# A change to a kernel

A Trainium2 kernel in raw Bass. Each change is traced through the code before it is run; then its result is given, and at the end why.

## The inputs

From the reference program:

~~~python
D_MODEL = 1024
BATCH = 1
SEQ = 256
DEPTH = 2
CHUNK = 64
Q_BLOCK = 128
MEM_LEN = 256
A_HEADS = 8
A_HEAD_DIM = 64
A_LEFT_CHUNKS = 8
A_BAND = (A_LEFT_CHUNKS + 1) * CHUNK
A_REL_MIN = -(CHUNK - 1)
A_REL_MAX = 256
A_REL_SIZE = A_REL_MAX - A_REL_MIN + 1
B_HEADS = 8
B_Q_LORA = 384
B_KV_LORA = 256
B_NOPE = 64
B_ROPE = 32
B_V = 64
ROPE_BASE = 10000.0
C_HEADS = 8
C_HEAD_DIM = 64
N_BRANCHES = 3
BRANCH_WIDTH = 512
A_COLS = 3 * A_HEADS * A_HEAD_DIM
B_COLS = B_Q_LORA + B_KV_LORA + B_ROPE
C_COLS = 3 * C_HEADS * C_HEAD_DIM
GATE_COLS = N_BRANCHES * D_MODEL
IN_COLS = A_COLS + B_COLS + C_COLS + C_HEADS + GATE_COLS
XA_HEADS = 4
XA_HEAD_DIM = 128
FFN_HIDDEN = ((8 * D_MODEL // 3 + 255) // 256) * 256
LN_EPS = 1e-5
RMS_EPS = 1e-6
CTX_LEN = 256
GRID_W = 64
A_WIDTH = 512
A_GROUPS = 4
CHUNK_2 = 128
B_QK_DIM = 64
B_V_DIM = 2 * B_QK_DIM
B_WIDTH = B_HEADS * B_V_DIM
QK_COLS = 2 * B_HEADS * B_QK_DIM
ROPE_THETA = 10000.0
C_WIDTH = 512
CONV_W = 3
N_BRANCH = 3
A_U = 0
def setup_inputs(seed=0):
    out = dict(first_inputs(seed))
    for name, value in second_inputs(seed + 1).items():
        if name != "x":
            out[name + "_2"] = value
    return out
def setup_inputs(seed=0):
    import zlib
    import numpy as np
    out = dict(_drawn_inputs(seed))
    spreads = {}
    factors = {'b_gate': 8.0,
     'b_q_norm': 8.0,
     'b_kv_norm': 8.0,
     'norm1_g_2': 4.497,
     'norm2_g_2': 18.791,
     'sgu_ln_g_2': 49.944,
     'sgu_b_2': 49.648,
     'q_norm_g_2': 29.551,
     'k_norm_g_2': 34.774,
     'lam_q1_2': 3.299,
     'lam_k1_2': 200.0,
     'lam_q2_2': 6.346,
     'lam_k2_2': 200.0,
     'subln_g_2': 200.0,
     'ffn_conv_b_2': 20.447}
    for name, (base, spread) in spreads.items():
        noise = np.random.default_rng([zlib.crc32(name.encode()), seed]).standard_normal(out[name].shape)
        drawn = base * np.exp(spread * noise) if base else spread * noise
        out[name] = __import__('jax').numpy.asarray(drawn.astype(out[name].dtype))
    for name, factor in factors.items():
        out[name] = (out[name] * factor).astype(out[name].dtype)
    return out
~~~

## The kernel

This version passes the check below. Parts that the changes do not touch are left out, as marked.

~~~python
from collections import Counter
from contextlib import ExitStack
import numpy as np
import concourse.bass as bass
from concourse import mybir
F32, F32R, I32, BF16 = mybir.dt.float32, mybir.dt.float32r, mybir.dt.int32, mybir.dt.bfloat16
ALU, ACT, AX = mybir.AluOpType, mybir.ActivationFunctionType, mybir.AxisListType
P, D, T, L = 128, 1024, 256, 2
KD = D // P
CH = 512
SLOTS, RAWS, UNIT = 4, 7, 1024
FFN = 2816
NCH = FFN // 256
LN_EPS, RMS_EPS = 1e-5, 1e-6
ALPHA = (2 * L) ** 0.25
# ... lines 16 to 19 left out
QL, KVL, NH = 384, 256, 8
QK_COL, V_COL, CIN_COL, GATE2_COL = 1024, 3072, 4096, 5632
SW = 384
HEADS = 3 * NH
P1 = dict(ln_mix_g=0, ln_mix_b=8, ln_xa_g=16, ln_xa_b=24, ln_ffn_g=32, ln_ffn_b=40, q_norm=48, kv_norm=51, forget=53)
NP1 = 54
# ... lines 26 to 35 left out
GATES = 0
# ... lines 37 to 43 stand in the diff
Q2, K2, VL, VC, YB, MG, GB, S2 = 0, 8, 24, 32, 40, 48, 56, 64
# ... lines 45 to 55 left out
ADA_XA, ADA_LN_XA, ADA_LN_FFN = (6, 7), (8, 9), (10, 11)
HIDDEN = FFN // P
# ... lines 58 to 60 left out
        at = c // 2 * CH + c % 2 * P
# ... lines 62 to 72 left out
    for half in range(2):
# ... lines 74 to 77 left out
    units, plain, mixed = [], set(), []
# ... lines 79 to 103 left out
    def out(w, kn):
        wide(w, kn - 2)
        for half in range(2):
            unit(w, [(kn - 2, half * CH), (kn - 1, half * CH)], CH)
# ... lines 108 to 137 left out
        first = len(units)
        start = len(units)
        chunk(v["xa_w_kv"][l], 0)
        keys = len(units)
# ... lines 142 to 148 left out
        rows = units[late:]
# ... lines 150 to 197 left out
    for at in mixed:
# ... lines 199 to 204 left out
    def next(self, sem, n=1, view=""):
        self.seen[(sem.name, view)] += n
        return self.seen[(sem.name, view)]
    def ahead(self, sem, n=1, view=""):
        return self.seen[(sem.name, view)] + n
    def skip(self, sem, n=1, view=""):
        self.seen[(sem.name, view)] += n
def run(steps):
    for _ in steps:
        pass
def advance(steps, n):
    for _ in range(n):
        next(steps)
def build(nc, a, split, n_first):
# ... lines 219 to 221 left out
    with ExitStack() as ctx:
# ... lines 223 to 225 left out
        in_both = ctx.enter_context(nc.sbuf_tensor("in_both", [P, 2, KD * T], F32R))
        in_hi, in_lo = in_both[:, 0, :], in_both[:, 1, :]
        Z = sb("Z", 72 * T)
        br_hi, br_lo = sb("br_hi", 16 * T, F32R), sb("br_lo", 16 * T, F32R)
# ... lines 230 to 235 left out
        c1, c2 = sb("c1", NC1), sb("c2", NC2 + 4)
        rope_t = sb("rope_t", T)
        par1_all, par2_all = sb("par1_all", L * NP1), sb("par2_all", L * NP2)
# ... lines 239 to 241 left out
        small = sb("small", 256)
# ... lines 243 to 245 left out
        share = sb("share", 1)
        both_parts = sb("both_parts", NH, F32R, 64)
        forget_both = sb("forget_both", T, F32R, 64)[:, :]
        lin = ctx.enter_context(nc.psum_tensor("lin", [P, 2, 2 * CH], F32))
        aux = ctx.enter_context(nc.psum_tensor("aux", [P, 4, CH], F32))
        def sem(name):
            return ctx.enter_context(nc.semaphore(name))
        hi_ready = sem("hi_ready")
        lo_pool = sem("lo_pool")
        units_used = sem("units_used")
        x_ready = sem("x_ready")
        x_hi = sem("x_hi")
# ... lines 258 to 266 stand in the diff
        var_ready = sem("var_ready")
        std_ready = sem("std_ready")
        inverse_ready = sem("inverse_ready")
        inverse_wide = sem("inverse_wide")
        tiles_done = sem("tiles_done")
# ... lines 272 to 344 left out
        x_landed = [sem(f"x_landed{i}") for i in range(3)]
# ... lines 346 to 348 left out
        const2_landed = sem("const2_landed")
        par_landed = sem("par_landed")
# ... lines 351 to 356 left out
        lin_free = [sem(f"lin_free{i}") for i in range(2)]
        def zt(i, n=1):
            return Z[:, i * T:(i + n) * T]
        def three(ap, n):
            return ap.rearrange("p (n t) -> p n t", n=n)
        def over(ap, n, parts=P):
            return ap.unsqueeze(1).to_broadcast([parts, n, T])
        def half(h):
            return slice(h * 4 * T, (h + 1) * 4 * T)
        def lin_tile(p, j):
            return lin[:, p, j * T:(j + 1) * T]
# ... lines 368 to 408 left out
        def probs_tr(e):
# ... lines 410 to 416 stand in the diff
        def inverse_out(b):
            return aux[:, b, 0:T]
        shares, share_copy = aux[:, 0, T:2 * T], probs[:, 0:T]
        token_std, token_inverse = small[:, 48:50], small[:, 50:52]
# ... lines 421 to 430 stand in the diff
            return aux[:, (2, 3, 1)[k % 3], 0:T]
        block = ctx.enter_context(nc.Block())
# ... lines 433 to 444 stand in the diff
                    sp.wait_ge(lo_pool, order[freed] + 1)
                elif freed >= 0:
                    sp.wait_ge(mod_used, freed - order[freed] + 1)
                if i == n_first:
                    sp.dma_start(context, a["ctx_t"]).then_inc(ctx_landed, 16)
# ... lines 450 to 465 left out
        def _(pe):
# ... lines 467 to 471 left out
            def next_unit(whole=True):
                s = n[0]
                n[0] += 1
                if whole:
                    pe.wait_ge(hi_ready, s + 1)
                else:
                    pe.wait_ge(head_hi, 1)
                return whi[s % SLOTS], wlo[s % SLOTS], s + 1
            def low_part(unit):
                pe.wait_ge(lo_pool, unit)
# ... lines 482 to 533 left out
            def feature_chunk(*args, **kw):
                run(feature_units(*args, **kw))
            def token_product(out, xh, xl, wh, wl, start, stop):
                token_high(out, xh, xl, wh, start)
                return token_low(out, xh, wl, stop)
            def token_high(out, xh, xl, wh, start):
                pe.matmul(out, xh, wh, start=start, stop=False, skip_group_check=True)
                pe.matmul(out, xl, wh, start=False, stop=False, skip_group_check=True)
            def token_low(out, xh, wl, stop):
                return pe.matmul(out, xh, wl, start=False, stop=stop, skip_group_check=True)
# ... lines 544 to 582 left out
            def wide_unit(out, k, kn, src):
                xh, xl = src
                wh, wl, low = next_unit()
                for j in range(KD):
                    high_product(out(j), wh[:, j * P:(j + 1) * P], tile(xh, k), tile(xl, k), k == 0 and j % 2 == 0)
                low_part(low)
                for j in range(KD):
                    mm = low_product(out(j), wl[:, j * P:(j + 1) * P], tile(xh, k), k == kn - 1)
# ... lines 591 to 597 stand in the diff
                for c in range(4):
                    for i in range(2):
                        w = slice(i * CH + c * P, i * CH + (c + 1) * P)
# ... lines 601 to 634 stand in the diff
                    for k in (2 * q, 2 * q + 1):
                        rows = slice(32 * (k % 4), 32 * (k % 4) + 32)
                        mm = pe.matmul(shares[rows, :], ones[:, 0:32], zt(tiles + k), start=(k < 4), stop=(k >= 4), skip_group_check=True)
                if last == 4:
                    mm.then_inc(shares_done, 1)
            def token_var(b):
                pe.wait_ge(shares_ready, t.next(shares_ready))
                for tt in range(2):
                    mm = pe.matmul(square_sums(b)[:, tt:tt + 1], share_copy[:, tt * P:(tt + 1) * P], share[:, :],
                                   start=(tt == 0), stop=True, skip_group_check=True)
                mm.then_inc(var_ready, 1)
            def spread_inverse(b):
                pe.wait_ge(inverse_ready, t.next(inverse_ready))
                for tt in range(2):
                    mm = pe.transpose(inverse_out(b)[:, tt * P:(tt + 1) * P], token_inverse[:, tt:tt + 1].to_broadcast([P, P]), ident)
                mm.then_inc(inverse_wide, 1)
            def gate_up(p, after=()):
                pe.wait_ge(lin_free[p], t.next(lin_free[p]))
                for k0 in (0, KD // 2):
# ... lines 654 to 660 left out
                    for k, up, w in blocks:
                        mm = low_product(lin[:, p, up * CH:up * CH + T], wl[:, w], tile(in_hi, k), k == KD - 1)
# ... lines 663 to 672 stand in the diff
                        high_product(aux_tile(j), wh[:, j * P:(j + 1) * P], high, lower, c == 0 and j % 2 == 0)
# ... lines 674 to 676 left out
                    mm.then_inc(units_used, 1)
# ... lines 678 to 688 left out
                        down(c - FIRST_DOWN)
# ... lines 690 to 697 stand in the diff
                    j = 32 * (k % 4)
# ... lines 699 to 859 left out
            def first_layer(l, fill):
# ... lines 861 to 880 left out
                token_chunk(0, (br_hi, br_lo), kn=4, base=4)
# ... lines 882 to 901 stand in the diff
# ... lines 902 to 905 left out
                for h in range(4):
# ... lines 907 to 913 left out
# ... lines 914 to 959 stand in the diff
# ... lines 960 to 1083 left out
            def second_layer(kts, rotate, start, stored=False):
# ... lines 1085 to 1115 left out
                token_chunk(0)
# ... lines 1117 to 1123 stand in the diff
            pe.wait_ge(setup_done, t.next(setup_done))
# ... lines 1125 to 1142 left out
        def _(act):
            t = Count()
            n = [0]
            def hi_part():
                i = n[0]
                n[0] += 1
                if i < n_units and split[i]:
                    s = order[i]
                    act.wait_ge(landed[i % RAWS], 16 * (i // RAWS + 1))
                    act.wait_ge(units_used, s + 1)
                    act.activation(whi[s % SLOTS][:, :], raw[i % RAWS][:, :], ACT.Copy).then_inc(hi_ready, 1)
            def hi_parts(count):
                for _ in range(count):
                    hi_part()
# ... lines 1157 to 1166 left out
            def input_hi(dst, src):
                act.wait_ge(x_ready, t.next(x_ready))
                act.activation(dst, src, ACT.Copy).then_inc(x_hi, 1)
            def root(dst, src, done, scale, e):
                act.activation(dst, src, ACT.Sqrt, bias=eps[0:dst.shape[0], e:e + 1], scale=scale).then_inc(done, 1)
            def halves_hi(src):
                for h in range(2):
# ... lines 1174 to 1187 stand in the diff
            def latent_square(q):
                act.activation(zt(MG + 2 * q, 2), x[:, quarter(q)], ACT.Square).then_inc(sq_ready, 1)
# ... lines 1190 to 1290 left out
            def first_layer(l):
# ... lines 1292 to 1304 left out
                for p in range(PAIRS):
# ... lines 1306 to 1311 left out
                    advance(fill, BEFORE_PV[p])
# ... lines 1313 to 1341 stand in the diff
                last = l == L - 1
                if last:
                    act.wait_ge(ctx_landed, t.next(ctx_landed, 16))
                for q in range(4):
                    if last:
                        act.activation(zt(MG + 2 * q, 2), context[:, quarter(q)], ACT.Square).then_inc(ctx_sq, 1)
# ... lines 1348 to 1358 left out
            def memory_heads():
# ... lines 1360 to 1379 left out
                hi_part()
# ... lines 1381 to 1401 stand in the diff
                def first_tiles(units):
                    hi_parts(units)
                    if conv:
                        act.wait_ge(conv_out, t.next(conv_out))
                        src = zt(GB, 2)
# ... lines 1407 to 1512 left out
            def second_layer(l, x, kts, rotate, normed=None):
# ... lines 1514 to 1586 left out
                hi_parts(1)
# ... lines 1588 to 1602 stand in the diff
            act.drain()
# ... lines 1604 to 1606 left out
            act.wait_ge(par_landed, t.next(par_landed, 32))
# ... lines 1608 to 1644 left out
        def _(dve):
# ... lines 1646 to 1650 left out
            def tt_(dst, a0, b0, op):
                return dve.tensor_tensor(dst, a0, b0, op)
# ... lines 1653 to 1658 left out
            def lo_parts(count):
                run(units(count))
            def units_done():
                dve.wait_ge(units_used, order[n[0] - SLOTS] + SLOTS)
            def chunk_done(count):
                lo_parts(count)
                units_done()
            def par1(name, l, k=0, count=1):
                c = l * NP1 + P1[name] + k
                return par1_all[:, c:c + count]
# ... lines 1669 to 1671 left out
            def input_lo(dst, src, hi):
                dve.wait_ge(x_hi, t.next(x_hi))
                tt_(dst, src, hi.bitcast(F32), ALU.subtract).then_inc(inputs_ready, 1)
            def half_lo(h, src):
                input_lo(in_lo[:, half(h)], src[:, half(h)], in_hi[:, half(h)])
            def split_halves(src, scale=None, shift=None):
                for h in range(2):
# ... lines 1679 to 1685 left out
                    settle().then_inc(x_ready, 1)
                half_lo(1, src)
            def quarters_done(first):
                dve.wait_ge(tiles_done, t.next(tiles_done))
                yield first
# ... lines 1691 to 1742 stand in the diff
                return tt_(mods_all[:, rows:rows + 2 * count].rearrange("p (t s) -> p t s", s=2), src.rearrange("p (t s) -> p t s", s=2),
                           par2("ada_b", l, tile, count).unsqueeze(2).to_broadcast([P, count, 2]), ALU.add)
            def unit_bias(l, c):
                modulation_bias(l, 4 * c, lin[:, 1, CH:CH + 16], 8).then_inc(lin_free[1], 1)
# ... lines 1747 to 1899 left out
            def first_layer(l):
# ... lines 1901 to 1929 left out
                for d in range(2):
# ... lines 1931 to 1934 left out
                    tt_(two[:, half(d)], out, two[:, half(d)], ALU.add).then_inc(lin_free[1 - d], 1)
                    settle().then_inc(merged, 1)
                    psum_lo(d, 1 - d)
# ... lines 1938 to 1979 stand in the diff
                    dve.tensor_reduce(stat(h, "minus"), three(aux[:, h % 2, :], 2), AX.X, ALU.max, negate=True)
# ... lines 1981 to 2004 left out
            def context_quarter(q):
                tt_(three(ctx_scaled[:, quarter(q)], 2), three(context[:, quarter(q)], 2), over(ctx_scale, 2), ALU.mult)
                settle()
                for k in (2 * q, 2 * q + 1):
# ... lines 2009 to 2015 stand in the diff
# ... lines 2016 to 2067 left out
                if context_norm:
                    dve.wait_ge(inverse_wide, t.next(inverse_wide))
                    copy(ctx_scale, inverse_out(0)).then_inc(ctx_inverse, 1)
# ... lines 2071 to 2076 stand in the diff
                if context_norm:
# ... lines 2078 to 2107 left out
            def copy_shares():
                dve.wait_ge(shares_done, t.next(shares_done))
                copy(share_copy, shares).then_inc(shares_ready, 1)
# ... lines 2111 to 2166 left out
                    o, u, w = zt(S2 + 4 + k), lin_tile(1, k), par2("conv", l, 4 * (1, 0, 2)[tap] + k)
# ... lines 2168 to 2383 left out
            settle().then_inc(setup_done, 1)
# ... lines 2385 to 2391 stand in the diff
            copy(both_parts[:, :], c1[0:64, C1["both"]:C1["both"] + NH])
            rows = slice(64, 128)
# ... lines 2394 to 2403 left out
            dve.tensor_scalar(turns, ang, 1 / pi2, column["quarter"], ALU.mult, ALU.add)
# ... lines 2405 to 2414 left out
            dve.tensor_scalar(rope_turned, r, column["turn"], 3.1415925, ALU.add, ALU.min)
# ... lines 2416 to 2447 left out
    half = 16
# ... lines 2449 to 2461 left out
    c2 = np.zeros((P, NC2 + 4), np.float32)
# ... lines 2463 to 2477 left out
def kernel(**inputs):
# ... lines 2479 to 2481 left out
    def feature_major(w):
        return w.reshape(T, KD, P).transpose(2, 1, 0).reshape(P, KD * T)
    c1, c2 = shape_constants()
    one = [tiles(v[n]) for n in ("ln_mix_g", "ln_mix_b", "ln_xa_g", "ln_xa_b", "ln_ffn_g", "ln_ffn_b")]
    forget = np.pad(v["b_forget"], ((0, 0), (0, P - NH)))[:, :, None]
    par1 = np.concatenate(one + [tiles(v["b_q_norm"]), tiles(v["b_kv_norm"]), forget], -1)
    conv = tiles(v["conv_w_2"]).transpose(0, 2, 1, 3).reshape(L, P, 12)
# ... lines 2489 to 2492 left out
    par2 = np.concatenate([tiles(v["norm1_g_2"]), tiles(v["norm2_g_2"]), tiles(v["sgu_ln_g_2"])] + twice
# ... lines 2494 to 2500 stand in the diff
        rel=relative_tiles(v["a_rel_bias"]), gate_bias=v["b_gate"].reshape(6 * L, CH),
# ... lines 2502 to 2506 left out
    args = {n: nc.dram_tensor(f"in_{n}", w.shape, mybir.dt.from_np(w.dtype), kind="ExternalInput").ap()
            for n, w in data.items()}
    args["out"] = nc.dram_tensor("out_x", (P, KD * T), F32, kind="ExternalOutput").ap()
    args["kv_store"] = nc.dram_tensor("kv_store", (P, 16 * T), F32, kind="Internal").ap()
# ... lines 2511 to 2514 left out
~~~

## The check

Each version is built for the chip and then run in the instruction-level simulator with its race detector on. The run must end, and the outputs must be finite and agree with the reference within bounds. A version can fail by a data race, a semaphore race, a deadlock, NaN or inf, wrong values, a read of memory that it has not written, or a refusal by the build. The simulator fills memory that was never written with NaN and refuses most reads of bytes that still belong to an earlier tile.

## Change 1, to the kernel above

~~~diff
--- before.py
+++ after.py
@@ -37,7 +37,8 @@
 BQ, BK, BV, CQ, CK, CV = 24, 32, 40, 44, 48, 52
 TMP, LAT, KR, LSQ, FT = 56, 60, 65, 66, 60
 MERGED, MEM = 40, 48
-XK, XV, XQ, LNSQ = 0, 4, 8, 16
+X_FIRST, LN_ROWS, NORMAL = 32, 32, 40
+XK, XV, XQ = 0, 4, 8
 LATB = 11
 HALVES, QUARTERS, TILES = (0, 4), (0, 2, 4, 6), tuple(range(8))
 PARTS = (0, 1), (2, 3), (4, 5), (6,), (7,)
@@ -258,9 +259,15 @@
         first_hi = sem("first_hi")
         inputs_ready = sem("inputs_ready")
         resid_ready = sem("resid_ready")
+        x_tok_landed = sem("x_tok_landed")
+        rows_landed = sem("rows_landed")
+        rows_used = sem("rows_used")
+        ln_var = sem("ln_var")
+        ln_std = sem("ln_std")
+        ln_inverse = sem("ln_inverse")
+        normal_ready = sem("normal_ready")
+        normal_turned = sem("normal_turned")
         resid2 = sem("resid2")
-        mean_ready = sem("mean_ready")
-        centred = sem("centred")
         sq_ready = sem("sq_ready")
         shares_done = sem("shares_done")
         shares_ready = sem("shares_ready")
@@ -410,7 +417,6 @@
             return probs[:, (2 + e) * CH:(3 + e) * CH]
         mod_out = aux[:, 3, SW:SW + 2 * TURN]
         late_columns = aux[:, 0, 0:16]
-        mean_out = aux[:, 1, 0:T]
         head_root = aux[:, 3, 0:16]
         def square_sums(b):
             return aux[:, b, CH - 2:CH]
@@ -421,10 +427,24 @@
         ctx_scale, ctx_scaled = q_st[:, 0:T], zt(MERGED, 8)
         def quarter(q):
             return slice(q * CH, (q + 1) * CH)
-        def scaled(q):
-            return aux[:, 2 + q % 2, :]
+        x_first, ln_rows, normal = zt(X_FIRST, 8), zt(LN_ROWS, 8), zt(NORMAL, 8)
+        def token_piece(buf, tt, h):
+            return buf[:, tt * D + h * CH:tt * D + (h + 1) * CH]
+        def rows_bank(tt, h):
+            return aux[:, 2 * tt + h, :]
+        def memory_bank(tt, h):
+            return lin[:, 1 - tt, h * CH:(h + 1) * CH]
         def normal_tile(k):
-            return aux[:, (2, 3, 0)[k % 3], 0:T]
+            return aux[:, k % 4, k // 4 * T:(k // 4 + 1) * T]
+        def piece_stats(tt, h):
+            c = 64 + 12 * tt + 6 * h
+            return small[:, c:c + 6]
+        def token_moments(tt):
+            return small[:, 88 + 2 * tt:90 + 2 * tt]
+        def token_scale(tt):
+            return small[:, 50 + tt:51 + tt]
+        def token_shift(tt):
+            return small[:, 52 + tt:53 + tt]
         rows_psum = aux[:, 3, :]
         rope_turned, rope_sine = aux[64:128, 3, 0:T], aux[64:128, 2, 0:T]
         def scaled_tile(k):
@@ -433,12 +453,13 @@
         @block.sync
         def _(sp):
             t = Count()
-            sp.dma_start(x[:, quarter(0)], a["x_t"][:, quarter(0)]).then_inc(x_landed[0], 16)
+            sp.dma_start(x_first[:, quarter(0)], a["x_t"][:, quarter(0)]).then_inc(x_landed[0], 16)
             sp.dma_start(raw[0][:, 0:CH], a["wstream"][0:P, 0:CH]).then_inc(head_landed, 16)
-            between = {0: ((x[:, quarter(1)], a["x_t"][:, quarter(1)], x_landed[1]), (x[:, half(1)], a["x_t"][:, half(1)], x_landed[2]),
+            between = {0: ((x_first[:, quarter(1)], a["x_t"][:, quarter(1)], x_landed[1]), (x_first[:, half(1)], a["x_t"][:, half(1)], x_landed[2]),
                            (silc[:, :], a["c_pair"], c_landed)),
                        3: ((c1[:, :], a["const1"], const_landed), (par1_all[:, :], a["par1"], par_landed)),
-                       4: ((par2_all[:, :], a["par2"], par_landed),), RAWS: ((c2[:, :], a["const2"], const2_landed),)}
+                       4: ((par2_all[:, :], a["par2"], par_landed),), RAWS: ((c2[:, :], a["const2"], const2_landed),),
+                       6 * RAWS: ((x[:, :], a["x_tok"], x_tok_landed),)}
             for i in range(n_units):
                 freed = i - RAWS
                 if freed >= 0 and split[freed]:
@@ -591,7 +612,50 @@
                 mm.then_inc(units_used, 1)
             def aux_tile(j):
                 return aux[:, j // 2, (j % 2) * T:(j % 2 + 1) * T]
-            def last_blocks(out, k, h, src, between=None):
+            def tokens(buf, k, tt):
+                return buf[:, k * T + tt * P:k * T + (tt + 1) * P]
+            def rows_unit(out, k, first, src):
+                xh, xl = src
+                wh, wl, low = next_unit()
+                for tt in range(2):
+                    for h in range(2):
+                        token_high(out(tt, h), tokens(xh, k, tt), tokens(xl, k, tt), wh[:, h * CH:(h + 1) * CH], first)
+                low_part(low)
+                for tt in range(2):
+                    for h in range(2):
+                        mm = token_low(out(tt, h), tokens(xh, k, tt), wl[:, h * CH:(h + 1) * CH], False)
+                mm.then_inc(units_used, 1)
+            def last_rows(out, k, src):
+                xh, xl = src
+                units = next_unit(), next_unit()
+                for tt in range(2):
+                    for h, (wh, wl, low) in enumerate(units):
+                        if tt == 0:
+                            low_part(low)
+                        for i in range(2):
+                            w = slice(i * CH, (i + 1) * CH)
+                            mm = token_product(out(tt, h), tokens(xh, k + i, tt), tokens(xl, k + i, tt), wh[:, w], wl[:, w], False, i == 1)
+                        mm.then_inc(units_used if tt else tiles_done, 1)
+            def first_rows(second_half):
+                for k in range(KD - 2):
+                    if k in (0, KD // 2):
+                        pe.wait_ge(inputs_ready, t.next(inputs_ready))
+                    rows_unit(rows_bank, k, k == 0, (in_hi, in_lo))
+                    if k == 1:
+                        second_half()
+                last_rows(rows_bank, KD - 2, (in_hi, in_lo))
+            def turn(tt, tiles):
+                for k in tiles:
+                    mm = pe.transpose(normal_tile(k)[:, tt * P:(tt + 1) * P], normal[:, tt * D + k * P:tt * D + (k + 1) * P], ident)
+                return mm
+            def turn_first():
+                pe.wait_ge(resid_ready, t.next(resid_ready))
+                pe.wait_ge(normal_ready, t.next(normal_ready, 4))
+                turn(0, TILES)
+            def turn_second(q):
+                pe.wait_ge(normal_ready, t.next(normal_ready))
+                turn(1, (2 * q, 2 * q + 1)).then_inc(normal_turned, 1)
+            def last_blocks(out, k, h, src):
                 xh, xl = src
                 wh, wl, low = next_unit()
                 low_part(low)
@@ -601,34 +665,16 @@
                         mm = product(out(4 * h + c), wh[:, w], wl[:, w], tile(xh, k + i), tile(xl, k + i), False, i == 1)
                     if c == 1:
                         mm.then_inc(tiles_done, 1)
-                    if h and between and c in (1, 2):
-                        between(c)
                 mm.then_inc(units_used, 1)
-            def mixer_out(between=None, second_half=None):
+            def mixer_out(second_half):
                 for k in range(KD - 2):
                     if k in (0, KD // 2):
                         pe.wait_ge(inputs_ready, t.next(inputs_ready))
                     wide_unit(aux_tile, k, KD, (in_hi, in_lo))
-                    if k == 1 and second_half:
+                    if k == 1:
                         second_half()
                 for h in range(2):
-                    last_blocks(aux_tile, KD - 2, h, (in_hi, in_lo), between)
-            def early_means(c):
-                for q in (0, 1) if c == 1 else (2,):
-                    pe.wait_ge(resid_ready, t.next(resid_ready))
-                    for k in (2 * q, 2 * q + 1):
-                        rows = slice(32 * (k % 4), 32 * (k % 4) + 32)
-                        mm = pe.matmul(shares[rows, :], ones[:, 0:32], x[:, k * T:(k + 1) * T], start=(k < 4), stop=(k >= 2),
-                                       skip_group_check=True)
-                if c == 2:
-                    mm.then_inc(shares_done, 1)
-            def late_means():
-                pe.wait_ge(shares_ready, t.next(shares_ready))
-                pe.matmul(mean_out, share[:, :].to_broadcast([P, P]), share_copy, start=True, stop=False)
-                for k in (6, 7):
-                    pe.wait_ge(resid_ready, t.next(resid_ready))
-                    mm = pe.matmul(mean_out, ones, x[:, k * T:(k + 1) * T], start=False, stop=(k == KD - 1))
-                mm.then_inc(mean_ready, 1)
+                    last_blocks(aux_tile, KD - 2, h, (in_hi, in_lo))
             def group_squares(tiles, first, last, squared=sq_ready):
                 for q in range(first, last):
                     pe.wait_ge(squared, t.next(squared))
@@ -663,10 +709,13 @@
                     mm.then_inc(units_used, 1)
                     if k0 in after:
                         after[k0]()
-            def ffn(after=(), context_norm=False, between=None):
+            def ffn(after=(), context_norm=False, rows=False):
                 def down(c):
                     if c != 1:
                         pe.wait_ge(hid_lo, t.next(hid_lo))
+                    if rows:
+                        rows_unit(rows_bank, c % 6, c == 0, (br_hi, br_lo))
+                        return
                     wh, wl, low = next_unit()
                     high, lower = hidden_tile(br_hi, c), hidden_tile(br_lo, c)
                     for j in range(KD):
@@ -690,8 +739,10 @@
                 for c in range(LAST_DOWN - FIRST_DOWN + 1, HIDDEN - 2):
                     down(c)
                 pe.wait_ge(hid_lo, t.next(hid_lo, 2))
-                for h in range(2):
-                    last_blocks(aux_tile, (HIDDEN - 2) % 6, h, (br_hi, br_lo), between)
+                if rows:
+                    last_rows(rows_bank, (HIDDEN - 2) % 6, (br_hi, br_lo))
+                for h in range(0 if rows else 2):
+                    last_blocks(aux_tile, (HIDDEN - 2) % 6, h, (br_hi, br_lo))
             def modulation_tile(out, u, first, last):
                 w = next_raw()
                 for k in range(KD):
@@ -882,20 +933,17 @@
                 pe.wait_ge(y_lo_done, t.next(y_lo_done, 12))
                 token_chunk(1, (br_hi, br_lo), kn=4, base=8)
                 token_chunk(0, (br_hi, br_lo), kn=4, base=8, after={0: lambda: merged_transposes(0, GATES)})
-                mixer_out(early_means, second_half=lambda: merged_transposes(1, GATES))
+                first_rows(lambda: merged_transposes(1, GATES))
                 pe.wait_ge(inputs_ready, t.next(inputs_ready))
                 keys = feature_units(0, src=(br_hi, br_lo))
-                late_means()
-                advance(keys, 1)
-                group_squares(LNSQ, 0, 4)
-                advance(keys, 1)
-                token_var(1)
-                advance(keys, 1)
-                spread_inverse(1)
-                advance(keys, 1)
+                advance(keys, 2)
+                turn_first()
+                turn_second(0)
+                turn_second(1)
+                run(keys)
                 values = token_units(1, (br_hi, br_lo))
                 advance(values, 2)
-                feature_chunk(0, fresh=TILES)
+                feature_chunk(0, fresh=TILES, after={0: lambda: turn_second(2), 1: lambda: turn_second(3)})
                 advance(values, 1)
                 memory_scores(0)
                 memory_scores(1)
@@ -914,46 +962,41 @@
                     advance(fill, XA_BEFORE_T[h])
                 unit_columns(late_columns)
                 pe.wait_ge(lin_free[1], t.next(lin_free[1]))
-                out = lambda j: lin_tile(j // 4, j % 4)
                 for k in range(2):
                     pe.wait_ge(y_lo_done, t.next(y_lo_done))
-                    wide_unit(out, k, 4, (br_hi, br_lo))
+                    rows_unit(memory_bank, k, k == 0, (br_hi, br_lo))
                 pe.wait_ge(y_lo_done, t.next(y_lo_done, 2))
-                for h in range(2):
-                    last_blocks(out, 2, h, (br_hi, br_lo), early_means)
+                last_rows(memory_bank, 2, (br_hi, br_lo))
                 fill = norm_with_modulation()
                 last = l == L - 1
-                ffn(columns_behind(fill), last, early_means)
+                ffn(columns_behind(fill), last, True)
                 if last:
                     last_norm()
                 else:
                     return norm_with_modulation()
             def columns_behind(fill):
-                return {0: lambda: advance(fill, 1), 1: lambda: advance(fill, 1), 2: unit_columns}
+                def between(q):
+                    turn_second(q)
+                    advance(fill, 1)
+                return {0: lambda: between(2), 1: lambda: between(3), 2: unit_columns}
             def norm_with_modulation():
                 fill = modulation_units()
-                late_means()
-                advance(fill, 3)
-                group_squares(LNSQ, 0, 2)
+                advance(fill, 5)
+                turn_first()
+                turn_second(0)
                 advance(fill, 1)
-                group_squares(LNSQ, 2, 4)
-                advance(fill, 1)
-                token_var(1)
-                advance(fill, 1)
-                spread_inverse(1)
+                turn_second(1)
                 return fill
             def last_norm():
                 fill, units = modulation_units(), feature_units(0, fresh=QUARTERS)
-                late_means()
-                advance(fill, 2)
+                advance(fill, 3)
                 advance(units, 1)
-                group_squares(LNSQ, 0, 4)
+                turn_first()
+                advance(units, 1)
+                for q in range(4):
+                    turn_second(q)
                 advance(fill, 1)
                 advance(units, 1)
-                token_var(1)
-                advance(fill, 1)
-                advance(units, 1)
-                spread_inverse(1)
                 advance(fill, 4)
                 advance(units, 1)
                 unit_columns()
@@ -1117,7 +1160,7 @@
                 pe.wait_ge(yb_ready, t.next(yb_ready, 2))
                 token_chunk(1, (br_hi, br_lo), base=4)
                 token_chunk(0, (br_hi, br_lo), base=4, after={1: lambda: merged_transposes(0)})
-                mixer_out(second_half=lambda: merged_transposes(1))
+                mixer_out(lambda: merged_transposes(1))
                 rms()
                 ffn()
             pe.sem_inc(units_used, SLOTS)
@@ -1174,14 +1217,25 @@
                     input_hi(in_hi[:, half(h)], src[:, half(h)])
             def quarter_hi(q, src):
                 input_hi(in_hi[:, quarter(q)], src)
-            def squares(first, last):
+            def row_load(i):
+                if i:
+                    act.wait_ge(rows_used, i)
+                act.dma_start(ln_rows, a["ln_rows"][i:i + 1, :].to_broadcast([P, 2 * D])).then_inc(rows_landed, 16)
+            def token_root(tt):
+                act.wait_ge(ln_var, t.next(ln_var))
+                root(token_std[:, tt:tt + 1], token_moments(tt)[:, 1:2], ln_std, 1.0, 0)
+            def normalise(tt, first, last):
+                if first == 0:
+                    act.wait_ge(ln_inverse, t.next(ln_inverse))
                 for q in range(first, last):
-                    act.wait_ge(centred, t.next(centred))
-                    act.activation(zt(LNSQ + 2 * q, 2), x[:, quarter(q)], ACT.Square).then_inc(sq_ready, 1)
+                    c = slice(tt * D + q * T, tt * D + (q + 1) * T)
+                    act.activation(normal[:, c], x[:, c], ACT.Identity, bias=token_shift(tt), scale=token_scale(tt)).then_inc(normal_ready, 1)
             def normal_hi(name, l, k):
-                b = l * NP1 + P1[name + "_b"] + k
-                act.wait_ge(x_ready, t.next(x_ready))
-                act.activation(in_hi[:, k * T:(k + 1) * T], normal_tile(k), ACT.Identity, bias=par1_all[:, b:b + 1]).then_inc(x_hi if k else first_hi, 1)
+                g, b = l * NP1 + P1[name + "_g"] + k, l * NP1 + P1[name + "_b"] + k
+                if k % 2 == 0:
+                    act.wait_ge(normal_turned, t.next(normal_turned))
+                act.activation(in_hi[:, k * T:(k + 1) * T], normal_tile(k), ACT.Identity, bias=par1_all[:, b:b + 1],
+                               scale=par1_all[:, g:g + 1]).then_inc(x_hi if k else first_hi, 1)
             def norm_root(b, e):
                 act.wait_ge(var_ready, t.next(var_ready))
                 root(token_std, square_sums(b), std_ready, 1.0, e)
@@ -1313,29 +1367,34 @@
                     output_hi(p, 2, 2)
                     advance(fill, AFTER_PV[p])
                 act.dma_start(zt(MEM, 8), a["mem_t"]).then_inc(mem_landed, 16)
+                row_load(3 * l)
                 hi_parts(5)
                 merged_hi(0)
                 hi_parts(3)
                 merged_hi(1)
                 act.wait_ge(mem_landed, t.next(mem_landed, 16))
                 act.activation(br_hi[:, 0:8 * T], zt(MEM, 8), ACT.Copy).then_inc(x_hi, 1)
+                act.preload_act_table(ACT.Sqrt)
                 hi_parts(6)
-                squares(0, 4)
+                token_root(0)
+                normalise(0, 0, 4)
+                token_root(1)
+                normalise(1, 0, 4)
                 hi_parts(2)
-                norm_root(1, 0)
-                hi_part()
                 normal_hi("ln_mix", l, 0)
                 normal_hi("ln_mix", l, 1)
                 hi_part()
                 normal_hi("ln_mix", l, 2)
                 normal_hi("ln_mix", l, 3)
+                hi_part()
                 evacuate(0, 0, zt(XK, 4))
+                hi_parts(2)
                 normal_hi("ln_mix", l, 4)
                 normal_hi("ln_mix", l, 5)
                 hi_part()
                 normal_hi("ln_mix", l, 6)
                 normal_hi("ln_mix", l, 7)
-                hi_parts(4)
+                hi_parts(2)
                 evacuate(0, 0, zt(XQ, 4), scale=128 ** -0.5, more=1)
                 act.drain().then_inc(staged, 1)
                 memory_heads()
@@ -1381,21 +1440,27 @@
             def norm_with_modulation(l, name, split=True):
                 act.preload_act_table(ACT.Sqrt)
                 hi_parts(3)
-                squares(0, 4)
+                token_root(0)
+                normalise(0, 0, 4)
+                token_root(1)
                 if split:
-                    norm_root(1, 0)
+                    normalise(1, 0, 2)
                     normal_hi(name, l, 0)
                     normal_hi(name, l, 1)
+                    normalise(1, 2, 3)
                     hi_parts(3)
-                    for k in range(2, 6):
-                        normal_hi(name, l, k)
+                    normal_hi(name, l, 2)
+                    normal_hi(name, l, 3)
+                    normalise(1, 3, 4)
+                    row_load(3 * l + ("ln_xa", "ln_ffn").index(name) + 1)
+                    normal_hi(name, l, 4)
+                    normal_hi(name, l, 5)
                     hi_parts(2)
                     normal_hi(name, l, 6)
                     normal_hi(name, l, 7)
                 else:
-                    hi_parts(1)
-                    norm_root(1, 0)
-                    hi_parts(4)
+                    normalise(1, 0, 4)
+                    hi_parts(5)
                 act.wait_ge(mod_used, n[0] - order[n[0]])
                 act.activation(ytok[:, 2 * P:3 * P], lin[:, 1, 0:P], ACT.Copy).then_inc(mod_row, 1)
             def ffn(conv, context_norm=False):
@@ -1588,15 +1653,15 @@
             for p in range(2):
                 act.sem_inc(lin_free[p], 1)
             act.dma_start(ytok[:, 0:T].bitcast(I32), a["positions"].to_broadcast([P, T])).then_inc(pos_landed, 16)
-            input_hi(in_hi[:, quarter(0)], x[:, quarter(0)])
+            input_hi(in_hi[:, quarter(0)], x_first[:, quarter(0)])
             act.wait_ge(head_landed, 16)
             act.activation(whi[0][:, 0:CH], raw[0][:, 0:CH], ACT.Copy).then_inc(head_hi, 1)
             n[0] += 1
             act.wait_ge(landed[0], 16)
             act.activation(whi[0][:, CH:UNIT], raw[0][:, CH:UNIT], ACT.Copy).then_inc(hi_ready, 1)
-            input_hi(in_hi[:, quarter(1)], x[:, quarter(1)])
+            input_hi(in_hi[:, quarter(1)], x_first[:, quarter(1)])
             hi_part()
-            input_hi(in_hi[:, half(1)], x[:, half(1)])
+            input_hi(in_hi[:, half(1)], x_first[:, half(1)])
             hi_parts(SLOTS - 2)
             act.wait_ge(c_landed, t.next(c_landed, 16))
             act.activation(silc[:, :], silc[:, :], ACT.Silu)
@@ -1691,52 +1756,66 @@
                 chunk_done(1)
                 yield first + 1
             def residual(src, free=None):
-                for h in range(2):
-                    for q in quarters_done(2 * h):
-                        for at, width in ((0, T), (T, T)) if q == 3 else ((0, CH),):
-                            xs = x[:, q * CH + at:q * CH + at + width]
-                            i = dve.scalar_tensor_tensor(xs, xs, ALPHA, src(q)[:, at:at + width], ALU.mult, ALU.add)
-                            if free and q % 2 and at + width == CH:
-                                i.then_inc(free[h], 1)
+                for tt in range(2):
+                    for h in range(2):
+                        if tt:
+                            chunk_done(1)
+                        else:
+                            dve.wait_ge(tiles_done, t.next(tiles_done))
+                        xs = token_piece(x, tt, h)
+                        i = dve.scalar_tensor_tensor(xs, xs, ALPHA, src(tt, h), ALU.mult, ALU.add)
+                        if free and h:
+                            i.then_inc(free[1 - tt], 1)
+                        elif tt and h:
+                            i.then_inc(resid_ready, 1)
+                        settle()
+                        if free and tt and h:
                             settle().then_inc(resid_ready, 1)
-                        if q == 2:
-                            copy_shares()
-            def centre():
-                dve.wait_ge(mean_ready, t.next(mean_ready))
-                for q in range(4):
-                    tt_(three(x[:, quarter(q)], 2), three(x[:, quarter(q)], 2), over(mean_out, 2), ALU.subtract).then_inc(centred, 1)
+                        dve.bn_stats(piece_stats(tt, h), xs)
+                        if tt and h == 0:
+                            token_inverses(0)
+                    settle()
+                    dve.bn_aggr(token_moments(tt), small[:, 64 + 12 * tt:76 + 12 * tt])
+                    settle().then_inc(ln_var, 1)
+                token_inverses(1)
+            def token_inverses(tt):
+                dve.wait_ge(ln_std, t.next(ln_std))
+                dve.reciprocal(token_scale(tt), token_std[:, tt:tt + 1])
+                settle()
+                dve.scalar_tensor_tensor(token_shift(tt), token_moments(tt)[:, 0:1], -1.0, token_scale(tt), ALU.mult, ALU.mult)
+                settle().then_inc(ln_inverse, 1)
             def inverse_std():
                 dve.wait_ge(std_ready, t.next(std_ready))
                 dve.reciprocal(token_inverse, token_std).then_inc(inverse_ready, 1)
             def quarter_lo(q, src):
                 input_lo(in_lo[:, quarter(q)], src, in_hi[:, quarter(q)])
-            def scale_tiles(name, l):
-                dve.wait_ge(inverse_wide, t.next(inverse_wide))
-                for k in range(KD + 1):
-                    if k < KD:
-                        if k > 2:
-                            settle()
-                        dve.scalar_tensor_tensor(normal_tile(k), x[:, k * T:(k + 1) * T], par1(name + "_g", l, k), inverse_out(1),
-                                                 ALU.mult, ALU.mult).then_inc(x_ready, 1)
-                    if k:
-                        o, shift = slice((k - 1) * T, k * T), par1(name + "_b", l, k - 1)
-                        done = x_hi if k > 1 else first_hi
-                        dve.wait_ge(done, t.next(done))
-                        dve.scalar_tensor_tensor(in_lo[:, o], normal_tile(k - 1), shift, in_hi[:, o].bitcast(F32),
-                                                 ALU.add, ALU.subtract).then_inc(inputs_ready, 1)
-                        dve.tensor_scalar(x[:, o], normal_tile(k - 1), shift, None, ALU.add)
-                settle()
-            def scale_shift(name, l, between):
-                dve.wait_ge(inverse_wide, t.next(inverse_wide))
-                for q in range(4):
-                    tt_(three(scaled(q), 2), three(x[:, quarter(q)], 2), over(inverse_out(1), 2), ALU.mult)
+            def split_tiles(name, l):
+                for k in range(KD):
+                    o, tile = slice(k * T, (k + 1) * T), normal_tile(k)
+                    done = x_hi if k else first_hi
+                    dve.wait_ge(done, t.next(done))
+                    dve.tensor_scalar(tile, tile, par1(name + "_g", l, k), par1(name + "_b", l, k), ALU.mult, ALU.add)
                     settle()
-                    for k in (2 * q, 2 * q + 1):
-                        dve.tensor_scalar(x[:, k * T:(k + 1) * T], scaled(q)[:, k % 2 * T:(k % 2 + 1) * T], par1(name + "_g", l, k),
-                                          par1(name + "_b", l, k), ALU.mult, ALU.add)
-                    if q == 2:
-                        between()
-                settle()
+                    tt_(in_lo[:, o], tile, in_hi[:, o].bitcast(F32), ALU.subtract).then_inc(inputs_ready, 1)
+            def feature_tiles(name, l):
+                dve.wait_ge(normal_turned, t.next(normal_turned, 4))
+                for k in range(KD):
+                    dve.tensor_scalar(x[:, k * T:(k + 1) * T], normal_tile(k), par1(name + "_g", l, k), par1(name + "_b", l, k),
+                                      ALU.mult, ALU.add)
+                settle()
+            def token_rows():
+                gain, shift = ln_rows[:, 0:D], ln_rows[:, D:2 * D]
+                dve.wait_ge(rows_landed, t.next(rows_landed, 16))
+                for tt in range(2):
+                    s = slice(tt * D, (tt + 1) * D)
+                    tt_(x[:, s], normal[:, s], gain, ALU.mult)
+                    settle()
+                    yield
+                    i = tt_(x[:, s], x[:, s], shift, ALU.add)
+                    if tt:
+                        i.then_inc(rows_used, 1)
+                    settle()
+                    yield
             def modulation_bias(l, tile, src, count):
                 dve.wait_ge(mod_trans, t.next(mod_trans))
                 rows = l * 96 + 2 * tile
@@ -1938,42 +2017,40 @@
                     settle().then_inc(lin_free[1 - d], 1)
                 input_lo(br_lo[:, 0:8 * T], zt(MEM, 8), br_hi[:, 0:8 * T])
                 lo_parts(6)
-                residual(lambda q: aux[:, q, :])
-                lo_parts(1)
-                centre()
+                if l == 0:
+                    dve.wait_ge(x_tok_landed, t.next(x_tok_landed, 16))
+                residual(rows_bank)
+                lo_parts(4)
+                split_tiles("ln_mix", l)
+                rows = token_rows()
+                advance(rows, 2)
+                lo_parts(8)
+                memory_heads(l)
+                run(rows)
                 lo_parts(2)
-                copy_shares()
-                inverse_std()
-                lo_parts(1)
-                scale_tiles("ln_mix", l)
-                lo_parts(4)
-                lo_parts(4)
-                memory_heads(l)
-                lo_parts(2)
-                residual(lambda q: lin[:, q // 2, q % 2 * CH:(q % 2 + 1) * CH], lin_free)
+                residual(memory_bank, lin_free)
                 last = l == L - 1
-                norm_with_modulation(l, "ln_xa", ADA_LN_XA)
+                rows = norm_with_modulation(l, "ln_xa", ADA_LN_XA)
                 if last:
                     context_inverse()
-                ffn(l, False, last)
-                residual(lambda q: aux[:, q, :])
-                norm_with_modulation(l, "ln_ffn", ADA_LN_FFN, not last)
+                ffn(l, False, last, rows)
+                residual(rows_bank)
+                rows = norm_with_modulation(l, "ln_ffn", ADA_LN_FFN, not last)
+                if not last:
+                    run(rows)
             def context_inverse():
                 dve.wait_ge(ctx_landed, t.next(ctx_landed, 16))
                 layer_params(0, 1)
                 copy_shares()
                 inverse_std()
             def norm_with_modulation(l, name, chunks, split=True):
-                lo_parts(4)
-                centre()
-                copy_shares()
-                inverse_std()
-                lo_parts(4)
+                lo_parts(8)
                 if split:
-                    scale_tiles(name, l)
-                    unit_bias(l, chunks[0])
+                    split_tiles(name, l)
                 else:
-                    scale_shift(name, l, lambda: unit_bias(l, chunks[0]))
+                    feature_tiles(name, l)
+                unit_bias(l, chunks[0])
+                return token_rows()
             def memory_heads(l):
                 def highest(h):
                     dve.wait_ge(scores_done, t.next(scores_done))
@@ -2009,7 +2086,7 @@
                     u = ctx_scaled[:, k * T:(k + 1) * T]
                     dve.tensor_scalar(u, u, mscale[0][:, k:k + 1], mod[0][:, k:k + 1], ALU.mult, ALU.add)
                 settle().then_inc(x_ready, 1)
-            def ffn(l, conv, context_norm=False):
+            def ffn(l, conv, context_norm=False, rows=None):
                 def taps(c):
                     return [par2("ffn_conv", l, 16 * (c // 2) + 4 * (c % 2) + up, 4) for up in (0, 8)]
                 def convolved(u, o, w):
@@ -2071,6 +2148,8 @@
                     settle()
                 for c in range(2, HIDDEN):
                     hidden(c, 3 if FIRST_DOWN < c < HIDDEN - 1 else 2)
+                    if rows and c < 6:
+                        advance(rows, 1)
                     if context_norm and c % 4 == 1 and c < HIDDEN - 2:
                         context_quarter(c // 4 - 1)
                 lo_parts(3)
@@ -2385,7 +2464,7 @@
             for there, s in zip(x_landed, (quarter(0), quarter(1), half(1))):
                 dve.wait_ge(there, t.next(there, 16))
                 settle().then_inc(x_ready, 1)
-                input_lo(in_lo[:, s], x[:, s], in_hi[:, s])
+                input_lo(in_lo[:, s], x_first[:, s], in_hi[:, s])
             lo_parts(SLOTS)
             dve.wait_ge(pos_landed, t.next(pos_landed, 16))
             dve.wait_ge(const_landed, t.next(const_landed, 16))
@@ -2494,7 +2573,8 @@
                           + [tiles(v["subln_g_2"]), conv, taps, tiles(v["ada_b_2"])], -1)
     weights, n_first, split = stream(v)
     data = dict(
-        x_t=feature_major(v["x"]), ctx_t=feature_major(v["ctx_2"]), mem_t=feature_major(v["mem"]),
+        x_t=feature_major(v["x"]), x_tok=v["x"].reshape(2, P, D).transpose(1, 0, 2).reshape(P, 2 * D),
+        ln_rows=np.stack([np.concatenate([v[n + "_g"], v[n + "_b"]], -1) for n in ("ln_mix", "ln_xa", "ln_ffn")], 1).reshape(3 * L, 2 * D), ctx_t=feature_major(v["ctx_2"]), mem_t=feature_major(v["mem"]),
         positions=v["positions"], const1=c1, const2=c2, wstream=weights,
         par1=par1.transpose(1, 0, 2).reshape(P, L * NP1), par2=par2.transpose(1, 0, 2).reshape(P, L * NP2),
         c_pair=np.stack([tiles(v["c_2"][0]), tiles(v["c_ctx_2"])], -1).reshape(P, 2 * KD),
~~~

### Trace

1. Hunks in order.
 - Constants: X_FIRST = LN_ROWS = 32, NORMAL = 40. LNSQ is dropped.
 - Semaphores: x_tok_landed, rows_landed, rows_used, ln_var, ln_std, ln_inverse, normal_ready and normal_turned come in. mean_ready and centred go.
 - Views: x_first and ln_rows are Z tiles 32..39 and normal is Z tiles 40..47. normal_tile(k) is aux bank k % 4, half k // 4. Statistics sit in small[:, 50:54] and small[:, 64:92].
 - SP: x_t goes to x_first, and x_tok goes to x at unit 42.
 - PE: rows_unit, last_rows, first_rows, turn, turn_first and turn_second. The mean and square matmuls leave the norms. ffn gets rows.
 - PE first_layer, norms and last_norm are rescheduled around the turns.
 - ACT: row_load, token_root, normalise, and normal_hi with a scale. The norm sequences are rewritten.
 - DVE: residual by token with bn_stats, token_inverses, split_tiles, feature_tiles and token_rows.
 - Host: x_tok and ln_rows data.

2. Are rows_unit and last_rows sound in PSUM? Four outputs (tt, h) use banks 2*tt + h. Each is 512 fp32, one full bank. The first unit has `first` true, so each bank's first matmul starts its group and the rest accumulate. No second group opens in these banks. memory_bank gives lin[1] for tt = 0 and lin[0] for tt = 1, and `free[1 - tt]` names the same halves. Closed.

3. Can DVE read a bank before its last matmul? last_rows gives tiles_done twice for tt = 0, and residual takes one per piece. For tt = 1, units_used rises once per unit, and `chunk_done(1)` takes one each. With n = m + 4 afterwards, the wait is `order[m] + SLOTS`, which means every split unit before m is used. Both low parts are needed at tt = 0, and lo_parts runs four positions ahead. Closed.

4. Does resid_ready count correctly? Without free, the last scalar_tensor_tensor (tt = 1, h = 1) increments it. With free, that instruction increments free[0] and the settle increments resid_ready. That is one per norm, and turn_first takes one. aux or lin is therefore read out before the transposes begin. Closed.

5. Statistics: six columns per piece at 64, 70, 76 and 82 end at 88, and moments sit in 88..91. Each `settle()` separates bn_stats, bn_aggr and the reader. ln_var, ln_std and ln_inverse each rise twice per norm and are taken twice. token_std[:, 0:1] is column 48 and token_scale is 50 and 51, inside token_inverse but not otherwise used then. Closed.

6. Do in-place writes in split_tiles collide with turns in the same bank? Tile 0 and tile 4 share bank 0. In ln_mix, feature_chunk takes fresh tiles and calls turn_second(2) after unit 0, which reads tiles 0 and 1. DVE has then finished banks 0 and 1. turn_second(3) follows unit 1 and tiles 2, 3. ACT reaches tile 4 only after the third normal_turned. This closes for ln_mix on a unit covering two k tiles. In ffn, the lines that call after[1] are left out, so nothing rests on them.

7. row_load: i = 0 has no wait, then 1, 2, 3, 4 wait for rows_used at 1, 2, 3, 4. token_rows increments once when finished: ln_mix in `run(rows)`, ln_xa by four advances at c = 2..5, ln_ffn of layer 0 by `run(rows)`. Each increment precedes the ACT wait that needs it. Five loads meet five users, and the last ln_ffn loads none. Closed.

8. ctx_scaled is zt(MERGED, 8), the same tiles 40..47 as normal. The third advance, at c = 4, makes the last read of normal, and only after the fourth, at c = 5, does context_quarter(0) write. Both are DVE with a settle between. Closed for that pair.

9. Is x overwritten while ACT still reads it? token_rows starts after split_tiles, which took x_hi from normal_hi(7). ACT issued normalise(1, 3, 4) before that, and its normal_ready fed PE's turn, whose increment ACT waited on. Closed.

10. What does DVE wait on in feature_tiles? The line is `dve.wait_ge(normal_turned, t.next(normal_turned, 4))`. The semaphore is new, so every use of it is in the diff. PE increments it in turn_second. ACT takes it in normal_hi. DVE takes it only in feature_tiles, and split_tiles has neither next nor skip for it. Count.next does `self.seen[...] += n`, starting from nothing on DVE's own `t`.

11. Values: each norm raises normal_turned by 4. The runs are ln_mix, ln_xa and ln_ffn of layer 0, then ln_mix and ln_xa of layer 1, giving 20. feature_tiles runs only when `split` is false, that is `not last` false, at ln_ffn of layer 1. The wait needed is for 24. DVE's first next gives 4, so the wait passes at once.

12. Does something else order DVE behind the turns? Before feature_tiles stands lo_parts(8). PE's order in last_norm is three fill units, U1, turn_first, U2, four turn_second, one fill, U3, four fill, U4. In the stream these are positions P0..P0+11, in another order. After residual n = P0+4, so lo_parts(8) ends at P0+11, which is past U4. By the four-slot scheme its slot needs the unit four before it, which was used before this norm. The raw buffer for P0+11 needs P0+4 freed, a fill unit that PE uses before turn_first. No PE event after turn_second is required.

13. ACT's hi part for U4 follows normalise(1, 0, 4). In this branch ACT calls no normal_hi, so it never waits on normal_turned. DVE thus does not learn from ACT that PE has transposed normal.

14. The accesses: DVE `tensor_scalar(x[:, ...], normal_tile(k), ...)` reads aux banks 0..3. PE's `turn(0, TILES)` and `turn(1, ...)` write the same bytes and banks. The Trainium skill's PSUM page says engines touching one bank and quadrant need a semaphore between them. No semaphore orders these, so the pair is unordered on any schedule.

15. Earlier places: x_tok lands in x after x_first took over the initial load, and DVE waits x_tok_landed for l == 0. The setup's use of Z tiles 32..39 is left out, as is the ffn calling order in step 6. Neither shows a fault in the printed lines.

16. Ranking: the stale count in feature_tiles is certain from the printed lines, since 4 is asked where 24 is due. The values may even come out right if PE is quick, but the detector should see a DVE read of PSUM against unordered PE transposes. The semaphore wait itself is simply met early, so the forecast is a data race in the last layer's ln_ffn norm. The hidden ffn order leaves a small chance of an earlier hang.

Verdict before the run: it fails with a data race (chance of passing: 7 in 100).

### Result

The version failed with a data race.

~~~text
PsumBankConflict: PSUM bank conflict (core 0): DVE READ(aux) and the earlier PE WRITE(aux) both use PSUM bank 4, partitions 0-31, and nothing orders them: the earlier instruction is PE instruction #6416 and engine DVE is only synchronized with PE instructions through #6363.
Prior Instruction I-11084 :  PE Matmult out=[dt.float32@aux_set+256:[[2048, 128], [1, 128]]] in=[dt.float32@c1_set:[[1060, 128], [1, 128]], dt.float32@Z_set+10752:[[18432, 128], [1, 128]]] start_tensor_calc=True stop_tensor_calc=True is_transpose=True tile_size=(128, 128) tile_position=(0, 0) 
Current Instruction I-27530 : DVE TensorScalarPtr wait:S[normal_turned]>=4 out=[dt.float32@x_set:[[2048, 128], [1, 256]]] in=[dt.float32@aux_set:[[2048, 128], [1, 256]], dt.float32@par1_all_set+86:[[108, 128], [1, 1]], dt.float32@par1_all_set+94:[[108, 128], [1, 1]]] op0=AluOpType.mult reverse0=False op1=AluOpType.add reverse1=False apply_transpose=False is_tensor_scalar_addr=False is_scalar_tensor_tensor=False is_tensor_tensor_scan=False negate_second_output=False 
~~~

## Trying a fix

Steps 10 and 11 found it: the message's `normal_turned>=4` is the wait in `feature_tiles`, where 24 is due. DVE instruction I-27530 reads `aux` before PE's transpose I-11084 (#6416). DVE's count must advance by 4 in each `split_tiles` call, where those turns pass uncounted.

~~~diff
--- before.py
+++ after.py
@@ -1791,4 +1791,5 @@
                 input_lo(in_lo[:, quarter(q)], src, in_hi[:, quarter(q)])
             def split_tiles(name, l):
+                t.skip(normal_turned, 4)
                 for k in range(KD):
                     o, tile = slice(k * T, (k + 1) * T), normal_tile(k)
~~~

Five `split_tiles` calls skip 20, so `feature_tiles` waits for 24, which only the last `turn_second(3)` supplies. That orders all transposes, and ACT's reads of `x` behind them, before DVE's accesses. PE reaches that turn without needing `feature_tiles`, so a deadlock is unlikely. The remaining risk is a later fault that the early stop hid: the next PE write to the four `aux` banks, or wrong values in the second layer, both resting on left-out lines. Chance of passing: 78 in 100.

The patched version passed the check.

The passing run bears out the wait for 24 and shows no second fault; the patched version was not run on a chip. The patch cures the race, giving up only the overlap that the early wait allowed unsafely. In the cause, "must advance by 4 in each `split_tiles` call" is too strong: one advance by 20 before the wait in `feature_tiles` would give the same count. The cause is also wrong that I-27530 reads `aux` before I-11084: the message names the transpose as the earlier instruction and says that nothing orders the two. That pair is DVE's read of tile 0 and the `turn_first` write of tile 4, which share a bank but no bytes. No other printed wait shows this slip.

## Why change 1 failed

A wait for at least a count orders only what the counted increments follow, so an engine's running count has to include the earlier increments that it did not wait on. The rule comes from `Count.next` and the semaphore wait. Before the change, both `scale_tiles` and `scale_shift` took `inverse_wide` with `t.next`, so DVE's count advanced at every norm.

On a chip, the Trainium skill's PSUM page says that two engines in one bank and quadrant at the same time raise `PSUM_COLLISION` and return wrong data; without overlap DVE can still read tiles not yet transposed. The chip is exposed to the same race (not run). The rule comes from the code's count, the message and that page.

The trace in hindsight. The trace's forecast was right. Steps 10, 11 and 14 decided it: the message shows the early wait, and the patched version passes with the count that step 11 asks for.

Step 7's count holds: `row_load(3 * l)` gives 0 and 3, and the split norms give 1 and 2 in layer 0 and 4 in layer 1, which is five loads for five users.

Step 14 holds as a statement about order: the missing order is certain, while an overlap in time is not.

Step 12 rested partly on left-out slot code, steps 6 and 15 on left-out ffn and setup order. The message bears out step 12: DVE was synchronized only with PE instructions through #6363, before the transpose #6416. The patched version's pass clears steps 6 and 15 for the simulator.

To carry over. When the waits on a semaphore use a per-engine running count, and an engine waits on it only in some branches, count all increments that come before those meant by each wait and check that the engine's own counter has advanced over them.
